# A change to a kernel

A Trainium2 kernel in raw Bass. Each change is traced through the code before it is run; then its result is given, and at the end why.

## The inputs

From the reference program:

~~~python
D_MODEL = 1024
BATCH = 1
SEQ = 512
DEPTH = 4
DEC_BATCH = 1
DEC_SEQ = 32
PAST_LEN = 256
CHUNK = 64
EPS = 1e-6
NEG_INF = -1e30
MIXER_PATTERN = ('gla', 'band_attn', 'rglru')
GLA_HEADS = 4
GLA_DK = D_MODEL // 2 // GLA_HEADS
GLA_DV = D_MODEL // GLA_HEADS
GLA_GATE_RANK = 16
GLA_GATE_TAU = 16.0
GLA_IN = 2 * GLA_HEADS * GLA_DK + 2 * GLA_HEADS * GLA_DV
ATT_HEADS = 16
ATT_DH = D_MODEL // ATT_HEADS
ATT_PREV_CHUNKS = 8
ATT_BAND = ATT_PREV_CHUNKS * CHUNK
ATT_MAX_REL = 128
LRU_WIDTH = ((4 * D_MODEL // 3 + 255) // 256) * 256
LRU_BLOCKS = 16
LRU_BLOCK = LRU_WIDTH // LRU_BLOCKS
CONV_WIDTH = 4
LRU_C = 8.0
D_FF = ((8 * D_MODEL // 3 + 255) // 256) * 256
kernel_name = 'hybrid_streaming_encoder_step'
~~~

The reference program's inputs, by name, type and shape:

~~~text
x_prompt: float32 [1, 512, 1024]
x_sample: float32 [1, 32, 1024]
state_l0_gla: float32 [1, 4, 128, 256]
cache_l1_k: float32 [1, 256, 16, 64]
cache_l1_v: float32 [1, 256, 16, 64]
state_l2_h: float32 [1, 1536]
state_l2_conv: float32 [1, 3, 1536]
state_l3_gla: float32 [1, 4, 128, 256]
l0_norm_mix: float32 [1024]
l0_gla_w_in: float32 [1024, 3072]
l0_gla_w_gate_a: float32 [1024, 16]
l0_gla_w_gate_b: float32 [16, 512]
l0_gla_b_gate: float32 [512]
l0_gla_head_norm: float32 [256]
l0_gla_w_out: float32 [1024, 1024]
l0_norm_ffn: float32 [1024]
l0_ffn_w_in: float32 [1024, 5632]
l0_ffn_w_out: float32 [2816, 1024]
l1_norm_mix: float32 [1024]
l1_att_w_qkv: float32 [1024, 3072]
l1_att_rel_bias: float32 [16, 257]
l1_att_w_out: float32 [1024, 1024]
l1_norm_ffn: float32 [1024]
l1_ffn_w_in: float32 [1024, 5632]
l1_ffn_w_out: float32 [2816, 1024]
l2_norm_mix: float32 [1024]
l2_lru_w_in: float32 [1024, 3072]
l2_lru_conv_w: float32 [4, 1536]
l2_lru_conv_b: float32 [1536]
l2_lru_w_rgate: float32 [16, 96, 96]
l2_lru_b_rgate: float32 [1536]
l2_lru_w_igate: float32 [16, 96, 96]
l2_lru_b_igate: float32 [1536]
l2_lru_lambda: float32 [1536]
l2_lru_w_out: float32 [1536, 1024]
l2_norm_ffn: float32 [1024]
l2_ffn_w_in: float32 [1024, 5632]
l2_ffn_w_out: float32 [2816, 1024]
l3_norm_mix: float32 [1024]
l3_gla_w_in: float32 [1024, 3072]
l3_gla_w_gate_a: float32 [1024, 16]
l3_gla_w_gate_b: float32 [16, 512]
l3_gla_b_gate: float32 [512]
l3_gla_head_norm: float32 [256]
l3_gla_w_out: float32 [1024, 1024]
l3_norm_ffn: float32 [1024]
l3_ffn_w_in: float32 [1024, 5632]
l3_ffn_w_out: float32 [2816, 1024]
final_norm: float32 [1024]
~~~

## The kernel

This version passes the check below. Parts that the changes do not touch are left out, as marked.

~~~python
from contextlib import ExitStack
import concourse.bass as bass
from concourse import mybir
F32 = mybir.dt.float32
F32R = mybir.dt.float32r
U32 = mybir.dt.uint32
ALU = mybir.AluOpType
ACT = mybir.ActivationFunctionType
AX = mybir.AxisListType
ds = bass.ds
P = 128
D_MODEL, SEQ, DEC_SEQ, PAST = 1024, 512, 32, 256
TOK = SEQ + DEC_SEQ
HALF = TOK // 2
XT = D_MODEL // P
# ... lines 16 to 37 left out
LRU_W, LRU_BLK, CONV_W, LRU_C = 1536, 96, 4, 8.0
# ... lines 39 to 69 left out
FT = D_FF // P
FH = FT // 2
KMAX = 12
KQ = XT // 2
UP_PAIRS = ("CCSSSSSSSSS", "SSSSSSSSSSS")
# ... lines 75 to 80 stand in the diff
         ("l0_gla_head_norm", VT), ("l3_gla_head_norm", VT)]
VEC_B = [("l2_lru_conv_b", LT), ("l2_lru_b_rgate", LT), ("l2_lru_b_igate", LT), ("l2_lru_lambda", LT),
# ... lines 83 to 85 left out
    at, out = 0, {}
# ... lines 87 to 97 left out
    at, base = 0, {}
# ... lines 99 to 106 left out
def up_plan(layers):
    number, buffer, h_count, n = {}, {}, {}, 0
    for i in range(layers):
        for hf in range(2):
            run = 0
            for u, kind in enumerate(up_kinds(i, hf, layers)):
                h_count[i, hf, u] = max(h_count.values(), default=0) + (kind == "S")
                run = run + 1 if kind == "S" else 0
# ... lines 115 to 120 stand in the diff
    s_no, s_buf, h_no = up_plan(layers)
    b_no = {at: n for n, at in enumerate(at for at in s_no if s_buf[at] == "B")}
# ... lines 123 to 130 left out
    last = layers - 1
    ctx = ExitStack()
    with ctx:
        def sb(name, shape, dt=F32, c=ctx):
            return c.enter_context(nc.sbuf_tensor(name, shape, dt))
# ... lines 136 to 142 stand in the diff
        w_his, w_los = sb("w_hi", [P, 2 * KMAX + KQ, P], F32R), sb("w_lo", [P, 2 * KMAX + KQ, P], F32R)
        w_hi, w_lo = ([t[:, s * (KMAX + KQ):s * (KMAX + KQ) + KMAX, :] for s in range(2)] for t in (w_his, w_los))
        ident = sb("ident", [P, P])
# ... lines 146 to 156 left out
        rstd = sb("rstd", [P, TOK])
# ... lines 158 to 173 left out
        def make_ffn(a):
            with ExitStack() as c:
                sb("ffn_front0", [P, FH - 4, TOK], F32, c)
# ... lines 177 to 185 stand in the diff
        def make_gla(a):
            b = {n: a("gla_" + n, [P, TOK]) for n in
# ... lines 188 to 200 left out
                b["on"] = sb("gla_on", [P, XT, TOK], F32, c)
# ... lines 202 to 230 left out
        ST, FF, GL, AT, LR, EN = (with_region(m) for m in
                                  (make_start, make_ffn, make_gla, make_att, make_lru, make_end))
        slot = [ctx.enter_context(nc.psum_tensor(f"slot{s}", [P, 2, 512], F32)) for s in range(2)]
        aux = [ctx.enter_context(nc.psum_tensor(f"aux{i}", [P, 2, 512], F32)) for i in range(2)]
        A0, A1, A2, A3 = (aux[i // 2][:, i % 2, :] for i in range(4))
        def halves(ap):
            return ap.rearrange("p (a n) -> p a n", a=2)
        def one(t, m, cols=slice(0, TOK), rows=slice(0, P)):
            return t[rows, ds(m, 1), cols].rearrange("p a n -> p (a n)")
# ... lines 240 to 246 left out
        s_raw = [sem(f"raw_in{s}") for s in range(2)]
        s_mid, s_bm = sem("gla_mid"), sem("gla_b_from_mid")
        s_hi, s_lo, s_mm, s_free = sem("w_hi"), sem("w_lo"), sem("block_done"), sem("block_read")
        s_xt, s_x0, s_xhi, s_xlo = sem("x_turned"), sem("x_start"), sem("xg_hi"), sem("xg_lo")
        s_xsq, s_xad, s_sq = sem("x_square"), sem("square_added"), sem("squares_summed")
        s_st1, s_rms, s_inv, s_st2, s_rstd = (sem(n) for n in ("mean_mm", "rms", "inv_rms", "inv_spread", "inv_ready"))
# ... lines 253 to 260 stand in the diff
        s_asm = sem("gla_sample_scores")
        s_gbh, s_gbl = (sem("gla_" + n) for n in ("gate_b_then_low_hi", "gate_b_then_low_lo"))
        s_at0, s_sin, s_sout, s_hst, s_hrt, s_hn, s_on, s_yv, s_yhi, s_ylo = (sem("gla_" + n) for n in (
# ... lines 264 to 275 left out
        s_lyv, s_lyhi, s_lylo, s_tlm, s_tlr, s_tlo, s_le, s_l = (sem("lru_" + n) for n in (
            "y", "y_hi", "y_lo", "tail_turned", "tail_rows", "tail_out", "lam_exp", "lam"))
        s_xf, s_ym, s_ye, s_yd, s_ya, s_yo = (sem(n) for n in (
# ... lines 279 to 285 stand in the diff
        END_BANKS = ((A3, A2), (A0, A1))
        END_PARTS = ((slice(2 * P, TOK), (2, 3, QT)), (slice(0, 2 * P), (0, 1)))
# ... lines 288 to 318 left out
        def norm_after(i, what):
            if what == "mix_out":
                return f"l{i}_norm_ffn"
            return f"l{i + 1}_norm_mix" if i < last else "final_norm"
        def norm_no(i, name):
            if name == "mix_out":
                return stat_of[i, "ffn"]
            return stat_of[i + 1, "mix"] if i < last else stat_of["final"]
        def next_k(i, name):
            if name == "down0" and up_kinds(i, 1, layers)[0] == "S":
                return "seven"
            n = ORDER.index(name) + 1
            if n < len(ORDER):
                return {"mix_out": MIX_OUT_K[MIXERS[i]], "up0": XT, "down0": FH, "up1": XT, "down1": FH}[ORDER[n]]
            if i == last:
                return None
            return "low" if MIXERS[i + 1] == "gla" else XT
        def split_tiles(i, name):
# ... lines 337 to 346 stand in the diff
            return t[:, at:at + KQ, :].rearrange("p k n -> p (k n)")
        def tiles8(t, at):
            return t[:, at:at + 2 * KQ, :].rearrange("p (a k) n -> p a (k n)", k=KQ)
        def tiles_apart(t, at):
            return t[:, at:at + 3 * KQ, :].rearrange("p (a k) n -> p a (k n)", k=KQ)[:, 0:3:2, :]
        def one4(t, q):
            return t[:, :, ds(q, 1), :].rearrange("p a k n -> p a (k n)")
        def w_raw(at):
            if s_buf[at] == "B":
                return FF["raw_b"], 0, KQ
            return (raws, 0, KMAX) if pair_at(*at) % 2 == 0 else (raws, KMAX, 0)
# ... lines 358 to 360 left out
        def raw_apart(at):
            r, _, rest = w_raw(at)
            return tiles_apart(r, rest)
# ... lines 364 to 372 left out
        def low_part(par, n, tiles=None):
# ... lines 374 to 380 left out
        def _(sp):
# ... lines 382 to 409 left out
            def load(b, par, src, kt, free=None):
                if not (isinstance(b, int) and b < 2):
                    sp.wait_ge(*(free or (s_lo, b - 1)))
                sp.dma_start(raw[par][:, 0:kt, :], src).then_inc(s_raw[par], 16)
# ... lines 414 to 428 left out
            for i in range(layers):
# ... lines 430 to 532 left out
                for hf in range(2):
# ... lines 534 to 549 left out
                    def down_load(m2, free=None):
                        for j in range(2):
                            load(b0 + m2 * 2 + j, (b0 + j) % 2,
# ... lines 553 to 560 stand in the diff
            sp.wait_ge(s_ya, 1)
            sp.dma_start(y_rows[:, 3:4, :], EN["rows"][:, 3:4, :]).then_inc(s_yo, 16)
# ... lines 563 to 568 left out
        def _(act):
# ... lines 570 to 582 left out
            def xg_split(m, norm):
                act.activation(one(xg_hi, m), one(x, m), ACT.Copy, scale=gain(norm, m)).then_inc(s_xhi, 1)
# ... lines 585 to 647 left out
            def decay_abs():
# ... lines 649 to 652 left out
                act.activation(lam_t[0][:, :], lam_t[0][:, :], ACT.Exp, scale=-1.0).then_inc(s_le, 1)
            def gla(i, b0):
                gl = gla_no[i]
                def gate(h):
# ... lines 657 to 666 stand in the diff
                    act.wait_ge(s_bm, q + 1)
                    act.wait_ge(s_qe, q)
# ... lines 669 to 980 left out
            def project_out(i, name, b0, kt):
# ... lines 982 to 1005 left out
                else:
                    with act.Fori(1, XT // 2 - 1) as m2:
                        two(m2, kt)
                two(XT // 2 - 1, next_k(i, name))
            def raw_used(at, b):
                if s_buf[at] == "B":
                    for par in range(2):
                        raw_off[par] -= 16
                else:
                    raw_off[1 - b % 2] += 16
            def raw_landed(at, b):
                if s_buf[at] == "B":
                    act.wait_ge(s_rawb, 48 * (b_no[at] + 1))
# ... lines 1019 to 1021 left out
            def hi_sums(at, b, prev):
                act.wait_ge(s_ws, 3 * s_no[at] + 1)
                act.wait_ge(s_mm, b - 1)
                act.activation(tiles8(w_his, w_slots(b % 2)[0]), tiles8(FF["s"], 0), ACT.Copy).then_inc(s_wh, 1)
            def hi_a11(at, b, prev):
                raw_landed(at, b)
                if prev == "S":
                    act.wait_ge(s_pr, 4 * s_no[at] - 2)
                else:
                    act.wait_ge(s_mm, b)
                act.activation(tiles4(w_his, w_slots(b % 2)[4]), raw4(at, 1), ACT.Copy).then_inc(s_wh, 1)
            def hi_more_sums(at, b, prev):
                act.wait_ge(s_ws, 3 * s_no[at] + 3)
                if prev == "S":
                    act.wait_ge(s_pr, 4 * s_no[at] - 1)
                else:
                    act.wait_ge(s_mm, b - 1)
# ... lines 1039 to 1056 stand in the diff
                else:
                    act.wait_ge(s_free, pair_at(i, hf, u) + 1)
                act.activation(FF["g"], FF["g"], ACT.Silu).then_inc(s_sg, 1)
            def h_high(i, hf, u, kinds):
                if kinds[u] == "S":
                    act.wait_ge(s_h, h_no[i, hf, u])
                else:
                    act.wait_ge(s_free, pair_at(i, hf, u) + 2)
                act.activation(one(FF["h_hi"], u), FF["u"], ACT.Copy).then_inc(s_hhi, 1)
# ... lines 1066 to 1079 stand in the diff
                    silu(i, hf, u, kinds)
                h_high(i, hf, u, kinds)
# ... lines 1082 to 1120 left out
            for i in range(layers):
# ... lines 1122 to 1124 left out
                for hf in range(2):
                    b0, q0, kinds = base[i, f"up{hf}"], (2 * i + hf) * FH, up_kinds(i, hf, layers)
                    for u in range(FH):
                        up_window(i, hf, u, kinds)
# ... lines 1129 to 1136 stand in the diff
                act.wait_ge(s_ea, c + 1)
                act.wait_ge(s_xad, XT - 3 + (XT - 2) * n)
                act.activation(sq_x[1][:, cols], one(x, XT - 1, cols), ACT.Square).then_inc(s_esq, 1)
                act.wait_ge(s_ym, XT - 2)
                act.activation(EN["xf"][1][:, cols], one(x, XT - 1, cols), ACT.Copy,
                               scale=gain("final_norm", XT - 1)).then_inc(s_exf, 1)
# ... lines 1143 to 1153 left out
        def _(dve):
# ... lines 1155 to 1172 left out
            def last_square(k):
                dve.wait_ge(s_xsq, XT * k)
                dve.wait_ge(s_xad, (XT - 2) * k)
                dve.tensor_tensor(sq_sum[:, :], sq_sum[:, :], sq_x[(XT - 1) % 2][:, :], ALU.add).then_inc(s_sq, 1)
            def xg_split(m, norm, u):
                dve.wait_ge(s_xhi, u + 1)
                dve.scalar_tensor_tensor(one(xg_lo, m), one(x, m), gain(norm, m), one(xg_hi, m).bitcast(F32),
                                         ALU.mult, ALU.subtract).then_inc(s_xlo, 1)
# ... lines 1181 to 1363 left out
                    dve.scalar_tensor_tensor(GL["on"][:, 2 * h + j, :], GL["o"][:, j, :], vec_a[:, hn + j:hn + j + 1],
                                             GL["inv"][:, :], ALU.mult, ALU.mult).then_inc(s_on, 1)
# ... lines 1366 to 1419 left out
                dve.tensor_tensor(GL["low"][mid, :], GL["low_in"][mid, :], GL["low"][mid, :].bitcast(F32),
                                  ALU.subtract).then_inc(s_gbl, 1)
# ... lines 1422 to 1644 left out
                def add(n):
                    m = LRU_OUT[n][0]
                    dve.wait_ge(s_mm, out + n + 1)
                    dve.tensor_tensor(halves(one(x, m)), slot[(out + n) % 2][:, :, 0:HALF], halves(one(x, m)),
                                      ALU.add).then_inc(s_free, 1)
# ... lines 1650 to 1696 left out
            def project_out(i, name, b0, kt):
# ... lines 1698 to 1726 left out
                two(XT // 2 - 1, next_k(i, name))
            raw_off = [0, 0]
            def raw_used(at, b):
                if s_buf[at] == "B":
                    for par in range(2):
                        raw_off[par] -= 16
                else:
                    raw_off[1 - b % 2] += 16
            def raw_landed(at, b):
                if s_buf[at] == "B":
                    dve.wait_ge(s_rawb, 48 * (b_no[at] + 1))
# ... lines 1738 to 1740 left out
            def w_sums(at, b):
                (r, first, rest), s, n, to = w_raw(at), FF["s"], 3 * s_no[at], sum_at(b % 2)
                raw_landed(at, b)
                dve.tensor_tensor(tiles8(s, to[0]), tiles8(r, rest), tiles4(r, first).unsqueeze(1).broadcast_to([P, 2, KQ * P]),
                                  ALU.add).then_inc(s_ws, 1)
                dve.wait_ge(s_ws, n + 1)
                dve.tensor_tensor(tiles4(s, to[2]), tiles4(s, to[0]), raw4(at, 1), ALU.add).then_inc(s_ws, 1)
                dve.wait_ge(s_ws, n + 2)
                dve.tensor_tensor(tiles4(s, to[3]), tiles4(s, to[2]), raw4(at, 2), ALU.add).then_inc(s_ws, 1)
            def lo_sums(at, b):
                to = w_slots(b % 2)[0]
                dve.wait_ge(s_wh, 3 * s_no[at] + 1)
                dve.tensor_tensor(tiles8(w_los, to), tiles8(FF["s"], 0), tiles8(w_his, to).bitcast(F32),
                                  ALU.subtract).then_inc(s_wl, 1)
            def lo_a11(at, b, n):
                to = w_slots(b % 2)[4]
                dve.wait_ge(s_wh, 3 * s_no[at] + n)
                dve.tensor_tensor(tiles4(w_los, to), raw4(at, 1), tiles4(w_his, to).bitcast(F32),
                                  ALU.subtract).then_inc(s_wl, 1)
            def lo_more_sums(at, b, n):
                to = min(w_slots(b % 2)[2:4])
                dve.wait_ge(s_wh, 3 * s_no[at] + n)
# ... lines 1763 to 1780 stand in the diff
                dve.wait_ge(s_hlo, (2 * at[0] + at[1]) * FH + at[2])
                if at[2] == 0:
                    dve.wait_ge(s_xd, XT * (2 * at[0] + 1))
                cd = up_banks(at[1], at[2], p0)[0]
# ... lines 1785 to 1795 left out
            def product(i, hf, u, kinds):
# ... lines 1797 to 1801 left out
                else:
                    dve.wait_ge(s_mm, b + 2)
                    dve.tensor_tensor(FF["y"][:, 2:4, :], up_banks(hf, u, p0)[1][:, :, 0:HALF], FF["y"][:, 0:2, :],
                                      ALU.mult).then_inc(s_free, 1)
            def h_low(i, hf, u):
# ... lines 1807 to 1818 stand in the diff
                dve.scalar_tensor_tensor(tq[:, 2, :], xq[:, 3, :], -1.0, tq[:, 0, :], ALU.mult, ALU.subtract).then_inc(s_tdve, 1)
# ... lines 1820 to 1826 stand in the diff
                at, b, p0 = (i, hf, u), pair_at(i, hf, u), pair_at(i, hf, u) % 2
                if kinds[u] == "S":
# ... lines 1829 to 1893 left out
            for i in range(layers):
# ... lines 1895 to 1897 left out
                for hf in range(2):
                    b0, q0, kinds = base[i, f"up{hf}"], (2 * i + hf) * FH, up_kinds(i, hf, layers)
                    for u in range(FH):
                        up_window(i, hf, u, kinds)
# ... lines 1902 to 1909 stand in the diff
                rows = slice(at, at + in_.shape[0])
# ... lines 1911 to 2372 left out
            def seven_products(i, hf, u, b):
# ... lines 2374 to 2376 left out
                def times(to, w_at, hi, lo, start, stop, low_ready):
# ... lines 2378 to 2382 left out
                    for k in range(KQ):
                        ins = pe.matmul(to, w_los[:, w_at + k, :], hi(k), start=False, stop=(stop and k == KQ - 1),
                                        skip_group_check=True)
# ... lines 2386 to 2388 left out
                def from_x(k0, half):
                    cols = slice(half * HALF, (half + 1) * HALF)
# ... lines 2391 to 2397 stand in the diff
                times(d_, at[1], *from_t(1), True, True, (s_wl, 3 * n + 1)).then_inc(s_pr, 1)
                pe.wait_ge(s_wh, third)
                times(b_, at[2], *from_t(2), True, True, (s_wl, third)).then_inc(s_mm, 1)
                pe.wait_ge(s_wh, 3 * n + 3)
                times(a, at[4], *from_x(0, 0), True, True, (s_wl, 3 * n + 3)).then_inc(s_pr, 1)
                pe.wait_ge(s_out7, 5 * n + 1)
                times(c, at[3], *from_x(KQ, 1), False, True, (s_wl, 3 * n + 3)).then_inc(s_pr, 1)
                pe.wait_ge(s_hi, b + 2)
# ... lines 2406 to 2411 stand in the diff
                    mm_block(b0, p0, kt, hi, lo, ready=ready, free=free)
                    whole_block(b0 + 1, 1 - p0, kt, hi, lo, free=free)
                with pe.Fori(1, XT // 2) as m2:
                    whole_block(b0 + m2 * 2, p0, kt, hi, lo)
                    whole_block(b0 + m2 * 2 + 1, 1 - p0, kt, hi, lo)
            for i in range(layers):
# ... lines 2418 to 2422 left out
                for hf in range(2):
                    b0 = base[i, f"up{hf}"]
                    kinds = up_kinds(i, hf, layers)
                    for u, kind in enumerate(kinds):
# ... lines 2427 to 2433 left out
                        else:
                            for j, bank in enumerate(up_banks(hf, u, b0 % 2)):
                                whole_block(b + j, (b0 + j) % 2, XT, xg_hi, xg_lo, bank=bank,
                                            free=b + j - 1 if hf == 0 and u == 1 else b - 2)
# ... lines 2438 to 2443 stand in the diff
        def _(pool):
# ... lines 2445 to 2464 left out
                def add(m, par):
                    pool.wait_ge(s_xsq, m + (XT * (k - 1) + 1))
                    if m > 1:
                        pool.wait_ge(s_xad, m + ((XT - 2) * (k - 1) - 1))
                    pool.tensor_tensor(sq_sum[:, :], sq_sum[:, :], sq_x[par][:, :], ALU.add).then_inc(s_xad, 1)
# ... lines 2470 to 2511 left out
            def lru(i, b0):
# ... lines 2513 to 2545 left out
                for n in range(XT * LRU_BLOCKS + LRU_PERIOD):
# ... lines 2547 to 2555 stand in the diff
         (1, LRU_W), (1, CPAD, LRU_W), (1, LRU_W), (1, CPAD, LRU_W), (1, 4, 128, 256), (1, 4, 128, 256)]
# ... lines 2557 to 2574 left out
~~~

## The check

Each version is built for the chip and then run in the instruction-level simulator with its race detector on. The run must end, and the outputs must be finite and agree with the reference within bounds. A version can fail by a data race, a semaphore race, a deadlock, NaN or inf, wrong values, a read of memory that it has not written, or a refusal by the build. The simulator fills memory that was never written with NaN and refuses most reads of bytes that still belong to an earlier tile. The race detector takes semaphore waits and drains, with what follows from them, as order. Queue order serves between TensorE's matmuls and transposes, except in the row-tile case below; on another engine it does not order a compute instruction's write after an earlier compute instruction's read, whatever the distance. It also counts as data races, when nothing orders them, two engines on one PSUM bank and 32-partition quadrant, reads included; two matmuls from different row tiles of one tiling mode into one bank and quadrant; and two Pool instructions in which different Q7 cores both read or both write the same 16 partitions, the cores being counted from each operand's start partition. A wait on an engine's compute instruction covers its earlier compute instructions. Most reads of SBUF or PSUM bytes last written under another tensor's name are refused, padding included.

## Change 1, to the kernel above

~~~diff
--- before.py
+++ after.py
@@ -75,6 +75,9 @@
 LAST_PAIRS = "SSSSSSSSSSS"
 T_X_AT, T_HI_AT = (1, 2, 5, 6), (3, 4, 7, 8)
 T_SUM_AT, T_LO_AT = (0, 3, 8, 11), (7, 8, 15, 16)
+H_SUM_AT, T_DVE, T_ACT = (0, 3, 7, 11), 32, 12
+DOWN_PAIRS = (3, 5)
+KX = FH - XT
 VEC_A = [("l0_norm_mix", XT), ("l0_norm_ffn", XT), ("l1_norm_mix", XT), ("l1_norm_ffn", XT),
          ("l2_norm_mix", XT), ("l2_norm_ffn", XT), ("l3_norm_mix", XT), ("l3_norm_ffn", XT),
          ("final_norm", XT), ("l0_gla_b_gate", 4), ("l3_gla_b_gate", 4),
@@ -115,6 +118,9 @@
                 if run:
                     number[i, hf, u], buffer[i, hf, u] = n, "BA"[(run - 1) % 2]
                     n += 1
+        for j in range(len(DOWN_PAIRS) if i < layers - 1 else 0):
+            number[i, "down", j], buffer[i, "down", j] = n, "BA"[j % 2]
+            n += 1
     return number, buffer, h_count
 def encoder_step(nc, d, o, layers=4):
     base, total_blocks = schedule(layers)
@@ -136,7 +142,13 @@
         def sem(name):
             return ctx.enter_context(nc.semaphore(name))
         x = sb("x", [P, XT, TOK])
+        with ExitStack() as front:
+            sb("xg_hi_front", [P, (XT - 2) * TOK + 2 * KX * P], F32, front)
+            down_v = sb("down_v", [P, HALF], F32, front)
         xg_hi = sb("xg_hi", [P, XT, TOK], F32R)
+        with ExitStack() as front:
+            sb("xg_lo_front", [P, (XT - 2) * TOK + 2 * KX * P], F32, front)
+            down_u2 = sb("down_u2", [P, HALF], F32, front)
         xg_lo = sb("xg_lo", [P, XT, TOK], F32R)
         raws = sb("raw", [P, 2 * KMAX, P])
         raw = [raws[:, s * KMAX:(s + 1) * KMAX, :] for s in range(2)]
@@ -177,9 +189,11 @@
                 xq = [sb(f"ffn_xq{n}", [P, 4, HALF], F32, c) for n in range(2)]
                 sb("ffn_front1", [P, FH - 4, TOK], F32, c)
                 tq = [sb(f"ffn_tq{n}", [P, 4, HALF], F32, c) for n in range(2)]
+                sb("ffn_front2", [P, 4 * HALF], F32, c)
+                hq, hs = (sb(n, [P, 4, KQ, HALF], F32, c) for n in ("ffn_h_whole", "ffn_h_sums"))
             b = dict(h_hi=a("h_hi", [P, FH, TOK], F32R), h_lo=a("h_lo", [P, FH, TOK], F32R), y=a("ffn_y", [P, 4, HALF]),
                      t_hi=a("ffn_t_hi", [P, 4, KQ, HALF], F32R), t_lo=a("ffn_t_lo", [P, 4, KQ, HALF], F32R),
-                     raw_b=a("ffn_raw_b", [P, 2 * XT, P]), s=a("ffn_w_sums", [P, 4 * KQ, P]), xq=xq, tq=tq)
+                     raw_b=a("ffn_raw_b", [P, 2 * XT, P]), s=a("ffn_w_sums", [P, 4 * KQ, P]), xq=xq, tq=tq, hq=hq, hs=hs)
             b["g"] = b["y"][:, 0:2, :].rearrange("p a n -> p (a n)")
             b["u"] = b["y"][:, 2:4, :].rearrange("p a n -> p (a n)")
             return b
@@ -253,8 +267,8 @@
         s_sg, s_h, s_hhi, s_hlo = sem("ffn_silu"), sem("ffn_h"), sem("h_hi"), sem("h_lo")
         s_rawb, s_ws, s_wh, s_wl, s_pr = (sem("seven_" + n) for n in ("raw_b_in", "w_sums", "w_hi", "w_lo", "product"))
         s_out7, s_dcp, s_tact, s_tdve, s_xd = sem("seven_summed"), sem("seven_d_b_copied"), sem("t_act"), sem("t_dve"), sem("x_from_scaled")
-        s_wb, s_gm, s_z, s_abs, s_exp, s_ln, s_mn, s_g, s_b, s_e, s_df, s_ekd = (sem("gla_" + n) for n in (
-            "gate_b_in", "gate_mm", "z", "abs", "exp", "ln", "min", "g", "cumsum", "exps", "diff", "exp_kd"))
+        s_wb, s_gm, s_z, s_ez, s_ln, s_mn, s_g, s_b, s_e, s_df, s_ekd = (sem("gla_" + n) for n in (
+            "gate_b_in", "gate_mm", "z", "abs_then_exp", "ln", "min", "g", "cumsum", "exps", "diff", "exp_kd"))
         s_qe, s_ke, s_kd, s_vtm, s_vte, s_kdm, s_kde, s_atm, s_ate, s_um, s_s, s_om, s_oe, s_sil = (sem("gla_" + n) for n in (
             "qe", "ke", "kd", "v_turned", "v_rows", "kd_turned", "kd_rows", "scores", "masked", "outer", "state",
             "o_mm", "o_read", "silu"))
@@ -279,7 +293,7 @@
             "end_x_gain", "end_turned", "end_rows", "end_scaled_dve", "end_scaled_act", "y_out"))
         s_eh, s_ea, s_esq, s_exf, s_esum, s_est, s_erms, s_einv, s_etn = (sem("end_part_" + n) for n in (
             "mm", "x", "square", "x_gain", "squares_summed", "mean_mm", "rms", "inv_rms", "turned"))
-        s_hp = sem("head_square")
+        s_hp, s_hx = sem("head_square"), sem("down_h_whole")
         def one3(t, n, a, b, parts=slice(0, P)):
             return t[parts, ds(n, 1), a:b].rearrange("p a n -> p (a n)")
         ORDER = ["mix_in", "mix_out", "up0", "down0", "up1", "down1"]
@@ -337,10 +351,16 @@
             return XT * (1 + 2 * i + (name == "down1"))
         v_sum, u2_sum = sq_x[0][:, 0:HALF], sq_x[1][:, 0:HALF]
         def up_banks(hf, u, p0):
-            pair = aux if u % 2 == 0 and (hf or u) else slot
+            pair = aux if hf != "down" and u % 2 == 0 and (hf or u) else slot
             return pair[p0], pair[1 - p0]
         def pair_at(i, hf, u):
+            if hf == "down":
+                return base[i, "down1"] + DOWN_PAIRS[u]
             return base[i, f"up{hf}"] + 2 * u
+        def extra_raw(p0):
+            return raw[p0][:, KQ:KQ + 2 * KX, :].rearrange("p (k a) n -> p k a n", a=2)
+        def extra(t):
+            return t[:, XT - 2:XT, :].rearrange("p a n -> p (a n)")[:, 0:2 * KX * P].rearrange("p (a k n) -> p a k n", a=2, k=KX)
         def w_slots(p0):
             return ((0, 4, 8, 12, 20, 16, 24), (20, 24, 16, 12, 4, 0, 8))[p0]
         def tiles4(t, at):
@@ -553,8 +573,33 @@
                                  wo[:, hf * FH:(hf + 1) * FH, ds(m2 * (2 * P) + j * P, P)], FH, free=None if j else free)
                     after = after_seven(i, hf, FH)
                     down_load(0, after and after[0])
-                    with sp.Fori(1, XT // 2) as m2:
-                        down_load(m2)
+                    if hf == 0 or i == last:
+                        with sp.Fori(1, XT // 2) as m2:
+                            down_load(m2)
+                        continue
+                    def wo_tiles(k0, k1, m, n=1):
+                        return wo[:, FH + k0:FH + k1, m * P:(m + n) * P]
+                    def pair_load(j):
+                        at = (i, "down", j)
+                        b, p1, m = pair_at(*at), pair_at(*at) % 2, DOWN_PAIRS[j]
+                        (into, first, rest) = w_raw(at)
+                        here, there = (s_rawb, s_rawb) if s_buf[at] == "B" else (s_raw[p1], s_raw[1 - p1])
+                        sp.dma_start(into[:, first:first + KQ, :], wo_tiles(0, KQ, m + 1)).then_inc(here, 16)
+                        sp.dma_start(into[:, rest:rest + KQ, :], wo_tiles(KQ, XT, m + 1)).then_inc(there, 16)
+                        sp.dma_start(into[:, rest + KQ:rest + 3 * KQ, :], wo_tiles(0, XT, m)).then_inc(there, 16)
+                    def extra_load(j):
+                        p1, m = pair_at(i, "down", j) % 2, DOWN_PAIRS[j]
+                        sp.dma_start(extra_raw(p1).rearrange("p k a n -> p k (a n)"), wo_tiles(XT, FH, m, 2)).then_inc(s_raw[p1], 16)
+                    sp.wait_ge(s_lo, b0)
+                    pair_load(0)
+                    load(b0 + 2, b0 % 2, wo_tiles(0, FH, 2), FH)
+                    sp.wait_ge(s_lo, b0 + 2)
+                    extra_load(0)
+                    sp.wait_ge(s_lo, b0 + 4)
+                    pair_load(1)
+                    sp.wait_ge(s_ws, 3 * s_no[i, "down", 1] + 1)
+                    extra_load(1)
+                    load(b0 + 7, (b0 + 7) % 2, wo_tiles(0, FH, XT - 1), FH, free=(s_lo, b0 + 7))
             y_rows = o[0].rearrange("a (t p) n -> (a p) t n", p=P)
             sp.wait_ge(s_yd, 1)
             sp.dma_start(y_rows[:, 2:3, :], EN["rows"][:, 2:3, :]).then_inc(s_yo, 16)
@@ -657,10 +702,10 @@
                     q = h + 4 * gl
                     act.wait_ge(s_z, q + 1)
                     act.wait_ge(s_g, q)
-                    act.activation(GL["ez"][:, :], GL["z"][:, :], ACT.Abs).then_inc(s_abs, 1)
-                    act.wait_ge(s_abs, q + 1)
-                    act.activation(GL["ez"][:, :], GL["ez"][:, :], ACT.Exp, scale=-1.0).then_inc(s_exp, 1)
-                    act.wait_ge(s_exp, q + 1)
+                    act.activation(GL["ez"][:, :], GL["z"][:, :], ACT.Abs).then_inc(s_ez, 1)
+                    act.wait_ge(s_ez, 2 * q + 1)
+                    act.activation(GL["ez"][:, :], GL["ez"][:, :], ACT.Exp, scale=-1.0).then_inc(s_ez, 1)
+                    act.wait_ge(s_ez, 2 * q + 2)
                     act.activation(GL["ez"][:, :], GL["ez"][:, :], ACT.Ln, bias=1.0).then_inc(s_ln, 1)
                 def decays(h):
                     q, dec = h + 4 * gl, GL["dec"][h % 2]
@@ -1039,18 +1084,67 @@
                 act.activation(tiles8(w_his, min(w_slots(b % 2)[2:4])), tiles8(FF["s"], 2 * KQ), ACT.Copy).then_inc(s_wh, 1)
             def hi_rest(at, b):
                 act.wait_ge(s_mm, b)
-                act.activation(tiles_apart(w_his, w_slots(b % 2)[5]), raw_apart(at), ACT.Copy).then_inc(s_hi, 2)
+                act.activation(tiles_apart(w_his, w_slots(b % 2)[5]), raw_apart(at), ACT.Copy).then_inc(s_hi, 1 if at[1] == "down" else 2)
                 raw_used(at, b)
+            def hi_extra(at, b):
+                p1, second = b % 2, at[2] > 0
+                act.wait_ge(s_raw[p1], (b - p1) * 8 + (16 + raw_off[p1]))
+                if second:
+                    act.wait_ge(s_mm, b)
+                act.activation(extra(xg_hi)[:, 0, :, :], extra_raw(p1)[:, :, 0, :], ACT.Copy)
+                act.activation(extra(xg_hi)[:, 1, :, :], extra_raw(p1)[:, :, 1, :], ACT.Copy, scale=-1.0).then_inc(s_hi, 1)
+            def t_half(i, q):
+                act.wait_ge(s_tdve, T_DVE * i + 16 + H_SUM_AT[q] + 3)
+                act.activation(one4(FF["t_hi"], q), one4(FF["hs"], q), ACT.Copy).then_inc(s_tact, 1)
+            def project_seven(i, b0):
+                p0 = b0 % 2
+                b3 = b0 + DOWN_PAIRS[0]
+                one_at, two_at = (i, "down", 0), (i, "down", 1)
+                def x_ready(m):
+                    act.wait_ge(s_xd, XT * (2 * i + 1) + m + 1)
+                    x_square(norm_no(i, "down1"), m, m % 2, first=(m == 0))
+                    xg_split(m, norm_after(i, "down1"))
+                split(b0 + 1, 1 - p0, FH)
+                t_half(i, 0)
+                t_half(i, 1)
+                split(b0 + 2, p0, FH)
+                x_ready(0)
+                t_half(i, 2)
+                t_half(i, 3)
+                hi_sums(one_at, b3, None)
+                hi_more_sums(one_at, b3, None)
+                hi_extra(one_at, b3)
+                x_ready(1)
+                hi_a11(one_at, b3, None)
+                hi_rest(one_at, b3)
+                x_ready(2)
+                copy_product(one_at, b3 % 2, "d")
+                copy_product(one_at, b3 % 2, "b")
+                hi_sums(two_at, b3 + 2, "S")
+                hi_a11(two_at, b3 + 2, "S")
+                hi_more_sums(two_at, b3 + 2, "S")
+                hi_rest(two_at, b3 + 2)
+                hi_extra(two_at, b3 + 2)
+                copy_product(two_at, b3 % 2, "d")
+                copy_product(two_at, b3 % 2, "b")
+                x_ready(3)
+                x_ready(4)
+                split(b0 + 7, 1 - p0, FH)
+                split(b0 + 8, p0, next_k(i, "down1"))
+                x_ready(5)
+                x_ready(6)
+                x_ready(7)
             def copy_product(at, p0, which):
                 n = s_no[at]
+                v_to, u2_to = (down_v[:, :], down_u2[:, :]) if at[1] == "down" else (v_sum, u2_sum)
                 if which == "d":
                     act.wait_ge(s_pr, 4 * n + 1)
                     if n:
                         act.wait_ge(s_out7, 5 * n)
-                    act.activation(v_sum, up_banks(at[1], at[2], p0)[0][:, 1, 0:HALF], ACT.Copy).then_inc(s_dcp, 1)
+                    act.activation(v_to, up_banks(at[1], at[2], p0)[0][:, 1, 0:HALF], ACT.Copy).then_inc(s_dcp, 1)
                 else:
                     act.wait_ge(s_mm, pair_at(*at) + 1)
-                    act.activation(u2_sum, up_banks(at[1], at[2], p0)[1][:, 1, 0:HALF], ACT.Copy).then_inc(s_dcp, 1)
+                    act.activation(u2_to, up_banks(at[1], at[2], p0)[1][:, 1, 0:HALF], ACT.Copy).then_inc(s_dcp, 1)
             def silu(i, hf, u, kinds):
                 if kinds[u] == "S":
                     act.wait_ge(s_out7, 5 * s_no[i, hf, u] + 4)
@@ -1066,14 +1160,14 @@
             def t_x(i, q):
                 norm, xq = f"l{i}_norm_ffn", FF["xq"][q % 2]
                 if q >= 2:
-                    act.wait_ge(s_tdve, 16 * i + T_SUM_AT[q - 2] + 3)
+                    act.wait_ge(s_tdve, T_DVE * i + T_SUM_AT[q - 2] + 3)
                 elif i:
-                    act.wait_ge(s_tdve, 16 * i)
+                    act.wait_ge(s_tdve, T_DVE * i)
                 act.activation(xq[:, 0:2, :].rearrange("p a n -> p (a n)"), one(x, q), ACT.Copy, scale=gain(norm, q))
                 act.activation(xq[:, 2:4, :].rearrange("p a n -> p (a n)"), one(x, q + KQ), ACT.Copy,
                                scale=gain(norm, q + KQ)).then_inc(s_tact, 1)
             def t_high(i, q):
-                act.wait_ge(s_tdve, 16 * i + T_SUM_AT[q] + 3)
+                act.wait_ge(s_tdve, T_DVE * i + T_SUM_AT[q] + 3)
                 act.activation(one4(FF["t_hi"], q), FF["tq"][q % 2][:, :, :], ACT.Copy).then_inc(s_tact, 1)
             def finish(i, hf, u, kinds):
                 if kinds[u] == "S":
@@ -1129,8 +1223,10 @@
                     finish(i, hf, FH - 1, kinds)
                     if i == last and hf == 1:
                         last_project(i, base[i, "down1"], FH)
+                    elif hf:
+                        project_seven(i, base[i, "down1"])
                     else:
-                        project_out(i, f"down{hf}", base[i, f"down{hf}"], FH)
+                        project_out(i, "down0", base[i, "down0"], FH)
             n, y_rows = stat_of["final"] - 1, o[0].rearrange("a (t p) n -> (a p) t n", p=P)
             for c, (cols, tiles) in enumerate(END_PARTS):
                 t = tiles[1]
@@ -1763,18 +1859,124 @@
                 dve.tensor_tensor(tiles8(w_los, to), tiles8(FF["s"], 2 * KQ), tiles8(w_his, to).bitcast(F32),
                                   ALU.subtract).then_inc(s_wl, 1)
             def lo_rest(at, b):
-                to = w_slots(b % 2)[5]
-                dve.wait_ge(s_hi, b + 2)
+                to, inc = w_slots(b % 2)[5], 1 if at[1] == "down" else 2
+                dve.wait_ge(s_hi, b + 1 if at[1:] == ("down", 1) else b + 2)
                 dve.tensor_tensor(tiles_apart(w_los, to), raw_apart(at), tiles_apart(w_his, to).bitcast(F32),
-                                  ALU.subtract).then_inc(s_lo, 2)
+                                  ALU.subtract).then_inc(s_lo, inc)
                 raw_used(at, b)
+            def lo_extra(at, b):
+                p1 = b % 2
+                dve.wait_ge(s_hi, b + 2 if at[2] else b + 1)
+                dve.tensor_tensor(extra(xg_lo)[:, 0, :, :], extra_raw(p1)[:, :, 0, :], extra(xg_hi)[:, 0, :, :].bitcast(F32),
+                                  ALU.subtract)
+                dve.scalar_tensor_tensor(extra(xg_lo)[:, 1, :, :], extra_raw(p1)[:, :, 1, :], -1.0,
+                                         extra(xg_hi)[:, 1, :, :].bitcast(F32), ALU.mult, ALU.subtract).then_inc(s_lo, 1)
             def c_plus_d(at, p0):
                 dve.wait_ge(s_dcp, 2 * s_no[at] + 1)
-                dve.tensor_tensor(v_sum, up_banks(at[1], at[2], p0)[0][:, 0, 0:HALF], v_sum, ALU.add).then_inc(s_out7, 1)
+                v = down_v[:, :] if at[1] == "down" else v_sum
+                dve.tensor_tensor(v, up_banks(at[1], at[2], p0)[0][:, 0, 0:HALF], v, ALU.add).then_inc(s_out7, 1)
             def a_plus_b(at, p0):
                 dve.wait_ge(s_pr, 4 * s_no[at] + 2)
                 dve.wait_ge(s_dcp, 2 * s_no[at] + 2)
-                dve.tensor_tensor(u2_sum, up_banks(at[1], at[2], p0)[1][:, 0, 0:HALF], u2_sum, ALU.add).then_inc(s_out7, 1)
+                u2 = down_u2[:, :] if at[1] == "down" else u2_sum
+                dve.tensor_tensor(u2, up_banks(at[1], at[2], p0)[1][:, 0, 0:HALF], u2, ALU.add).then_inc(s_out7, 1)
+            def down_middle(at, b):
+                n, cd = s_no[at], up_banks(at[1], at[2], b % 2)[0]
+                dve.wait_ge(s_pr, 4 * n + 4)
+                dve.wait_ge(s_out7, 5 * n + 2)
+                dve.wait_ge(s_xd, XT * (2 * at[0] + 1) + DOWN_PAIRS[at[2]])
+                dve.tensor_tensor(FF["y"][:, 1:3, :], cd[:, :, 0:HALF], down_u2[:, :].unsqueeze(1).broadcast_to([P, 2, HALF]),
+                                  ALU.add).then_inc(s_free, 1)
+                dve.tensor_tensor(down_v[:, :], down_v[:, :], down_u2[:, :], ALU.add).then_inc(s_out7, 1)
+                dve.wait_ge(s_free, b + 1)
+                dve.tensor_tensor(FF["y"][:, 1, :], FF["y"][:, 1, :], rstd[:, HALF:TOK], ALU.mult)
+            def down_ends(at, b):
+                n, ab = s_no[at], up_banks(at[1], at[2], b % 2)[1]
+                dve.wait_ge(s_mm, b + 2)
+                dve.wait_ge(s_out7, 5 * n + 3)
+                dve.tensor_tensor(FF["y"][:, 3, :], ab[:, 1, 0:HALF], down_v[:, :], ALU.add).then_inc(s_out7, 1)
+                dve.tensor_tensor(FF["y"][:, 0, :], ab[:, 0, 0:HALF], rstd[:, 0:HALF], ALU.mult).then_inc(s_free, 1)
+                dve.wait_ge(s_out7, 5 * n + 4)
+                dve.tensor_tensor(FF["y"][:, 2:4, :], FF["y"][:, 2:4, :], halves(rstd[:, :]), ALU.mult).then_inc(s_out7, 1)
+            def down_adds(at, b):
+                m = DOWN_PAIRS[at[2]]
+                dve.wait_ge(s_free, b + 2)
+                dve.tensor_tensor(one(x, m), FF["g"], one(x, m), ALU.add).then_inc(s_xd, 1)
+                dve.wait_ge(s_out7, 5 * s_no[at] + 5)
+                dve.tensor_tensor(one(x, m + 1), one(x, m + 1), FF["u"], ALU.subtract).then_inc(s_xd, 1)
+            def h_sum(i, q):
+                at, hq, tq = T_DVE * i + 16 + H_SUM_AT[q], FF["hq"][:, :, q, :], FF["hs"][:, :, q, :]
+                dve.wait_ge(s_hx, XT * i + 2 * q + 2)
+                dve.tensor_tensor(tq[:, 0:2, :], hq[:, 0:4:3, :], hq[:, 1:2, :].broadcast_to([P, 2, HALF]),
+                                  ALU.subtract).then_inc(s_tdve, 1)
+                dve.wait_ge(s_tdve, at + 1)
+                dve.scalar_tensor_tensor(tq[:, 2, :], hq[:, 3, :], -1.0, tq[:, 0, :], ALU.mult, ALU.subtract).then_inc(s_tdve, 1)
+                dve.wait_ge(s_tdve, at + 2)
+                dve.scalar_tensor_tensor(tq[:, 3, :], tq[:, 2, :], -1.0, hq[:, 2, :], ALU.mult, ALU.subtract).then_inc(s_tdve, 1)
+            def h_sum_low(i, q):
+                dve.wait_ge(s_tact, T_ACT * i + 8 + q + 1)
+                dve.tensor_tensor(one4(FF["t_lo"], q), one4(FF["hs"], q), one4(FF["t_hi"], q).bitcast(F32),
+                                  ALU.subtract).then_inc(s_tdve, 1)
+            def project_seven(i, b0):
+                p0, norm = b0 % 2, norm_after(i, "down1")
+                b3 = b0 + DOWN_PAIRS[0]
+                one_at, two_at = (i, "down", 0), (i, "down", 1)
+                def add(m, b):
+                    dve.wait_ge(s_mm, b + 1)
+                    if m:
+                        dve.wait_ge(s_xd, XT * (2 * i + 1) + m)
+                    dve.tensor_tensor(FF["y"][:, 0:2, :], slot[b % 2][:, :, 0:HALF], halves(rstd[:, :]), ALU.mult).then_inc(s_free, 1)
+                    dve.wait_ge(s_free, b + 1)
+                    dve.tensor_tensor(one(x, m), FF["g"], one(x, m), ALU.add).then_inc(s_xd, 1)
+                def low(m):
+                    xg_split(m, norm, m + split_tiles(i, "down1"))
+                split(b0 + 1, 1 - p0, FH)
+                h_sum(i, 0)
+                h_sum(i, 1)
+                h_sum_low(i, 0)
+                add(0, b0)
+                split(b0 + 2, p0, FH)
+                h_sum(i, 2)
+                low(0)
+                h_sum_low(i, 1)
+                h_sum(i, 3)
+                h_sum_low(i, 2)
+                w_sums(one_at, b3)
+                h_sum_low(i, 3)
+                add(1, b0 + 1)
+                lo_sums(one_at, b3)
+                lo_more_sums(one_at, b3, 2)
+                lo_extra(one_at, b3)
+                low(1)
+                add(2, b0 + 2)
+                lo_a11(one_at, b3, 3)
+                lo_rest(one_at, b3)
+                low(2)
+                c_plus_d(one_at, b3 % 2)
+                a_plus_b(one_at, b3 % 2)
+                w_sums(two_at, b3 + 2)
+                lo_sums(two_at, b3 + 2)
+                lo_a11(two_at, b3 + 2, 2)
+                lo_more_sums(two_at, b3 + 2, 3)
+                down_middle(one_at, b3)
+                down_ends(one_at, b3)
+                lo_rest(two_at, b3 + 2)
+                lo_extra(two_at, b3 + 2)
+                down_adds(one_at, b3)
+                c_plus_d(two_at, b3 % 2)
+                low(3)
+                low(4)
+                a_plus_b(two_at, b3 % 2)
+                split(b0 + 7, 1 - p0, FH)
+                down_middle(two_at, b3 + 2)
+                down_ends(two_at, b3 + 2)
+                down_adds(two_at, b3 + 2)
+                split(b0 + 8, p0, next_k(i, "down1"))
+                low(5)
+                low(6)
+                add(7, b0 + 7)
+                last_square(norm_no(i, "down1"))
+                low(7)
             def c_d_added(at, p0):
                 dve.wait_ge(s_pr, 4 * s_no[at] + 4)
                 dve.wait_ge(s_out7, 5 * s_no[at] + 2)
@@ -1807,12 +2009,12 @@
                 dve.wait_ge(s_hhi, (2 * i + hf) * FH + u + 1)
                 dve.tensor_tensor(one(FF["h_lo"], u), FF["u"], one(FF["h_hi"], u).bitcast(F32), ALU.subtract).then_inc(s_hlo, 1)
             def t_sum(i, q):
-                at, xq, tq = 16 * i + T_SUM_AT[q], FF["xq"][q % 2], FF["tq"][q % 2]
-                dve.wait_ge(s_tact, 8 * i + T_X_AT[q])
+                at, xq, tq = T_DVE * i + T_SUM_AT[q], FF["xq"][q % 2], FF["tq"][q % 2]
+                dve.wait_ge(s_tact, T_ACT * i + T_X_AT[q])
                 if q >= 2:
-                    dve.wait_ge(s_tdve, 16 * i + T_LO_AT[q - 2])
+                    dve.wait_ge(s_tdve, T_DVE * i + T_LO_AT[q - 2])
                 elif i:
-                    dve.wait_ge(s_tdve, 16 * i)
+                    dve.wait_ge(s_tdve, T_DVE * i)
                 dve.tensor_tensor(tq[:, 0:2, :], xq[:, 0:4:3, :], xq[:, 1:2, :].broadcast_to([P, 2, HALF]),
                                   ALU.subtract).then_inc(s_tdve, 1)
                 dve.wait_ge(s_tdve, at + 1)
@@ -1820,7 +2022,7 @@
                 dve.wait_ge(s_tdve, at + 2)
                 dve.scalar_tensor_tensor(tq[:, 3, :], tq[:, 2, :], -1.0, xq[:, 2, :], ALU.mult, ALU.subtract).then_inc(s_tdve, 1)
             def t_low(i, q):
-                dve.wait_ge(s_tact, 8 * i + T_HI_AT[q])
+                dve.wait_ge(s_tact, T_ACT * i + T_HI_AT[q])
                 dve.tensor_tensor(one4(FF["t_lo"], q), FF["tq"][q % 2][:, :, :], one4(FF["t_hi"], q).bitcast(F32),
                                   ALU.subtract).then_inc(s_tdve, 1)
             def finish(i, hf, u, kinds):
@@ -1902,8 +2104,10 @@
                     finish(i, hf, FH - 1, kinds)
                     if i == last and hf == 1:
                         last_project(i, base[i, "down1"], FH)
+                    elif hf:
+                        project_seven(i, base[i, "down1"])
                     else:
-                        project_out(i, f"down{hf}", base[i, f"down{hf}"], FH)
+                        project_out(i, "down0", base[i, "down0"], FH)
         @block.tensor
         def _(pe):
             def turn(out, in_, at=0):
@@ -2391,7 +2595,7 @@
                     return (lambda k: xg_hi[:, k0 + k, cols]), (lambda k: xg_lo[:, k0 + k, cols])
                 a11_second = u > 0 and up_kinds(i, hf, layers)[u - 1] == "S"
                 pe.wait_ge(s_free, b - 2)
-                pe.wait_ge(s_tdve, 16 * (i + 1))
+                pe.wait_ge(s_tdve, T_DVE * i + 16)
                 third = 3 * n + (3 if a11_second else 2)
                 pe.wait_ge(s_wh, 3 * n + 1)
                 times(c, at[0], *from_t(0), True, True, (s_wl, 3 * n + 1))
@@ -2406,6 +2610,63 @@
                 times(d_, at[5], *from_t(3), False, True, (s_lo, b + 2)).then_inc(s_pr, 1)
                 pe.wait_ge(s_out7, 5 * n + 2)
                 times(a, at[6], *from_x(KQ, 0), False, True, (s_lo, b + 2)).then_inc(s_mm, 1)
+            def seven_of_down(i, j):
+                at, h_hi, h_lo = (i, "down", j), FF["h_hi"], FF["h_lo"]
+                n, b = s_no[at], pair_at(*at)
+                (cd, ab), slots = up_banks("down", j, b % 2), w_slots(b % 2)
+                c, d_, a, b_ = cd[:, 0, 0:HALF], cd[:, 1, 0:HALF], ab[:, 0, 0:HALF], ab[:, 1, 0:HALF]
+                def times(to, w_at, hi, lo, start, low_ready):
+                    for k in range(KQ):
+                        pe.matmul(to, w_his[:, w_at + k, :], hi(k), start=(start and k == 0), stop=False, skip_group_check=True)
+                    for k in range(KQ):
+                        pe.matmul(to, w_his[:, w_at + k, :], lo(k), start=False, stop=False, skip_group_check=True)
+                    pe.wait_ge(*low_ready)
+                    for k in range(KQ):
+                        ins = pe.matmul(to, w_los[:, w_at + k, :], hi(k), start=False, stop=(start and k == KQ - 1),
+                                        skip_group_check=True)
+                    return ins
+                def of_t(s):
+                    return (lambda k: FF["t_hi"][:, s, k, :]), (lambda k: FF["t_lo"][:, s, k, :])
+                def of_h(k0, half):
+                    cols = slice(half * HALF, (half + 1) * HALF)
+                    return (lambda k: h_hi[:, k0 + k, cols]), (lambda k: h_lo[:, k0 + k, cols])
+                def rest_of(to, which, half, start):
+                    hi, lo = of_h(XT, half)
+                    for t, of, first in ((xg_hi, hi, True), (xg_hi, lo, False), (xg_lo, hi, False)):
+                        for k in range(KX):
+                            ins = pe.matmul(to, extra(t)[:, which, k, :], of(k), start=(start and first and k == 0),
+                                            stop=(t is xg_lo and k == KX - 1), skip_group_check=True)
+                    return ins
+                third = 3 * n + (3 if j else 2)
+                pe.wait_ge(s_free, b - 1)
+                pe.wait_ge(s_tdve, T_DVE * i + 32)
+                pe.wait_ge(s_wh, 3 * n + 1)
+                times(c, slots[0], *of_t(0), True, (s_wl, 3 * n + 1))
+                times(d_, slots[1], *of_t(1), True, (s_wl, 3 * n + 1)).then_inc(s_pr, 1)
+                pe.wait_ge(s_wh, third)
+                pe.wait_ge(s_free, b)
+                times(b_, slots[2], *of_t(2), True, (s_wl, third)).then_inc(s_mm, 1)
+                pe.wait_ge(s_wh, 3 * n + 3)
+                times(a, slots[4], *of_h(0, 0), True, (s_wl, 3 * n + 3)).then_inc(s_pr, 1)
+                pe.wait_ge(s_out7, 5 * n + 1)
+                times(c, slots[3], *of_h(KQ, 1), False, (s_wl, 3 * n + 3)).then_inc(s_pr, 1)
+                pe.wait_ge(s_hi, b + 2)
+                pe.wait_ge(s_lo, b + 2)
+                rest_of(c, 0, 1, False)
+                times(d_, slots[5], *of_t(3), False, (s_lo, b + 2))
+                rest_of(d_, 1, 0, False).then_inc(s_pr, 1)
+                pe.wait_ge(s_out7, 5 * n + 2)
+                times(a, slots[6], *of_h(KQ, 0), False, (s_lo, b + 2))
+                rest_of(a, 0, 0, False)
+                rest_of(b_, 1, 1, True).then_inc(s_mm, 1)
+            def project_seven(i, b0, ready):
+                p0, hi, lo = b0 % 2, FF["h_hi"], FF["h_lo"]
+                mm_block(b0, p0, FH, hi, lo, ready=ready, free=b0 - 2)
+                whole_block(b0 + 1, 1 - p0, FH, hi, lo, free=b0 - 2)
+                whole_block(b0 + 2, p0, FH, hi, lo)
+                seven_of_down(i, 0)
+                seven_of_down(i, 1)
+                whole_block(b0 + 7, 1 - p0, FH, hi, lo)
             def project_out(b0, kt, hi, lo, ready, free=None):
                 p0 = b0 % 2
                 if ready:
@@ -2438,6 +2699,8 @@
                     q0 = (2 * i + hf) * FH
                     if i == last and hf == 1:
                         last_project(base[i, "down1"], q0)
+                    elif hf:
+                        project_seven(i, base[i, "down1"], (s_hlo, lambda n: q0 + n + 1))
                     else:
                         project_out(base[i, f"down{hf}"], FH, FF["h_hi"], FF["h_lo"], (s_hlo, lambda n: q0 + n + 1), base[i, f"down{hf}"] - 2)
         @block.gpsimd
@@ -2547,9 +2810,18 @@
                     for g, m in groups_at(n):
                         group_step(g, m)
                 return ((s_tlo, 64),)
+            def whole_h(i):
+                pool.wait_ge(s_pr, 4 * s_no[i, 1, FH - 1] + 4)
+                for q in range(KQ):
+                    for half, k in ((0, q), (2, q + KQ)):
+                        pool.wait_ge(s_hlo, (2 * i + 1) * FH + k + 1)
+                        pool.tensor_tensor(FF["hq"][:, half:half + 2, q, :], halves(one(FF["h_hi"], k)).bitcast(F32),
+                                           halves(one(FF["h_lo"], k)).bitcast(F32), ALU.add).then_inc(s_hx, 1)
             for i in range(layers):
                 stored = {"gla": gla, "att": attention, "lru": lru}[MIXERS[i]](i, base[i, "mix_in"])
                 x_norm_sum(norm_no(i, "mix_out"), stored)
+                if i < last:
+                    whole_h(i)
                 x_norm_sum(norm_no(i, "down1"))
 _OUTS = [(1, SEQ, D_MODEL), (1, DEC_SEQ, D_MODEL), (1, 4, 128, 256), (1, 4, 128, 256),
          (1, SEQ, ATT_HEADS, ATT_DH), (1, SEQ, ATT_HEADS, ATT_DH), (1, DEC_SEQ, ATT_HEADS, ATT_DH), (1, DEC_SEQ, ATT_HEADS, ATT_DH),
~~~

### Trace

**Step 1. Hunks in order.**
- Constants: `H_SUM_AT`, `T_DVE` 32, `T_ACT` 12, `DOWN_PAIRS` (3, 5), `KX = FH - XT`.
- `up_plan`: two "down" entries per non-last layer, buffers B then A.
- SBUF: `down_v` under `xg_hi`, `down_u2` under `xg_lo`; `hq`, `hs` over FFN space.
- Semaphores: `s_abs` and `s_exp` merged into `s_ez`; new `s_hx`.
- Helpers: `up_banks`, `pair_at`, `extra_raw`, `extra`.
- SP: `pair_load`, `extra_load`, last load of block b0+7, on `s_rawb` and `s_raw`.
- ACT: gate on `s_ez`; `hi_rest` increment, `hi_extra`, `t_half`, `project_seven`, `copy_product`, `T_DVE` scaling.
- DVE: `lo_rest`, `lo_extra`, sums, `down_middle`, `down_ends`, `down_adds`, `h_sum`, `project_seven`.
- PE: `seven_of_down`, `project_seven`.
- Pool: `whole_h`.

**Step 2. Constants and shapes.** `D_FF` is 2816, so FT = 22, FH = 11, XT = 8, KQ = 4, KX = 3. `extra_raw(p)` is tiles 4 to 9 of `raw[p]`, six tiles. In `w_raw`, an even pair on A has first at 0..3 and rest at 12..23; the extra at 4..9 is clear of both. An odd pair has first at 12..15, rest at 0..11 and extra at 16..21, also clear.

**Step 3. The overlay in the xg tiles.** `extra(xg_hi)` covers 2·3·128 = 768 elements from the start of tile 6. `down_v` starts at exactly 768 and takes 272, ending at 1040, within 2·544 = 1088. The two do not overlap. Could `hi_extra(one_at)` overwrite xg while the up pairs still read it? ACT ran `hi_sums(one_at, b3, None)` first, with `act.wait_ge(s_mm, b - 1)`, i.e. b0+2, so PE is past all up blocks. `x_ready(6)` waits for `s_xd` of XT*(2i+1)+7, which comes after the second pair's adds, hence after its last `s_mm`. Those tiles are free by then.

**Step 4. The gate's merged semaphore.** Per q, Abs raises `s_ez` to 2q+1 and Exp to 2q+2. The waits `2 * q + 1` and `2 * q + 2` match, one engine increments, and each wait precedes the next increment.

**Step 5. The T counters.** DVE gives per layer 16 from the x sums, then: sum0 0..3, sum1 3..6, low0 7, sum2 7..10, low1 11, sum3 11..14, low2 15, low3 16. The starts are 0, 3, 7, 11, equal to `H_SUM_AT`; 32 in all. ACT gives 8+4 = 12. `h_sum` waits for `s_hx` at 2q+2, two Pool increments per q, 8 a layer.

**Step 6. `s_hi` and `s_lo`.** Pair one on ACT: `hi_extra` takes `s_hi` to b+1, then `hi_rest` to b+2. DVE `lo_extra` waits b+1 for j = 0 and `lo_rest` b+2. Pair two is reversed: `hi_rest` b+1, `hi_extra` b+2, with the matching waits in `lo_rest` and `lo_extra`. PE waits for b+2 on both. SP's `s_lo` waits of b0, b0+2, b0+4 and b0+7 can be reached: splits 0 to 2 give b0+3, pair one b0+5, pair two b0+7.

**Step 7. The `s_raw` ledger.** Let p1 = (b0+3) % 2 and b3 = b0+3. Suppose that before the pairs `s_raw[p1]` is C = (b3-p1)*8 + X, with X = `raw_off[p1]`. This is the convention that `(b - p1) * 8 + (16 + raw_off[p1])` expresses.

The DMAs that increment `s_raw[p1]` are:
- `pair_load(0)`, buffer B: all three go to `s_rawb`, nothing here.
- `extra_load(0)`: +16, to C+16.
- `pair_load(1)`, buffer A, first part, `here` = `s_raw[p1]`: to C+32.
- `extra_load(1)`: to C+48.
- `load(b0 + 7, (b0 + 7) % 2, ...)`, parity p1: to C+64.

**Step 8. Do the waits follow it?** `hi_extra(one_at, b3)` runs before `raw_used`, so it waits C+16: right. Then `hi_rest` calls `raw_used`, branch B: `raw_off[par] -= 16` for both, so the offset is X-16. Nobody adds the 16 that `extra_load(0)` brought. `raw_used` is printed whole on both engines and the diff does not touch it; neither `hi_extra`, `lo_extra` nor either `project_seven` changes `raw_off`.

**Step 9. Pair two.** b = b3+2. The convention for its first part gives (b3+2-p1)*8 + 16 + X - 16 = C+16. The DMA that fills the first four tiles brings C+32. The value C+16 was reached by `extra_load(0)`, long before. The last lines of `raw_landed` for buffer A are left out, but they must use this offset, since `raw_used` maintains it for them. For parity 1-p1 the result is C'+32, which both `there` DMAs must meet, so that half is right. Whether it also shows the first part landed is left open here: the Trainium skill's page on DMA states that completion is not FIFO per issuing engine and that a DMA's data is landed only at its full increment.

**Step 10. The printed wait.** `hi_extra(two_at, b3 + 2)` comes after `hi_rest`, whose A branch does `raw_off[1 - b % 2] += 16`, the other parity. Its own wait is therefore again C+16, while `extra_load(1)` finishes at C+48. Does anything else order it? `act.wait_ge(s_mm, b)` concerns PE only. SP issues `extra_load(1)` after `s_ws` reaches 3n+1; ACT passed waits on `s_ws` too, but these prove at most that the DMA may have been issued, not that it landed. ACT reads `extra_raw(p1)` while the DMA may write it. This wait is fully visible, and the race exists whatever the hidden lines hold.

**Step 11. Onward.** `split(b0 + 7, 1 - p0, FH)` by the same convention waits (b3+4-p1)*8 + 16 + X - 16 = C+32, against C+64 needed. The block could then be read before its load, so stale weights and wrong sums could follow. Later layers carry the deficit of 32. A semaphore race is possible as well, but it follows from the same missing order.

**Step 12. Remaining places.** `down_middle`, `down_ends`: `s_out7` gives 5 per pair (two sums, then 3, 4, 5), and the waits agree. `FF["y"][:, 1, :]` is rewritten without an increment, but `down_adds` waits for `s_free` b+2, from a later DVE instruction, which covers it. PSUM: down pairs use `slot` only, and PE waits for `s_free` b-1 and b before the two banks. Pool reads only SBUF in `whole_h`.

**Step 13. Weighing.** The extra loads add 16 each to `s_raw[p1]` and no offset accounts for them. The first consequence is an unordered DMA write against a DVE or ACT read of `raw` in the first layer's second down pair. It is present on every schedule for the detector. Wrong values would come after, with block b0+7. No deadlock is expected, as the waits are too low and never too high. The forecast is a data race.

Verdict before the run: it fails with a data race (chance of passing: 4 in 100).

### Result

The version failed with a data race.

~~~text
RaceCondition: Single-core race (core 0)
READ(raw) without proper synchronization with prior op WRITE(raw) that updates raw_in0 to 720, but this READ only waited on raw_in0 >= 704. The prior op is SDMA packets on HWDGE queue of SP (qSPDynamicHW) engines 0,1,2,3,4,5,6,7,8,9,10,11,12,13,14,15 (#153 on engine 0).
Prior Instruction I-304 :  SP DMACopy wait:S[seven_w_sums]>=64 out=[dt.float32@raw_set+512:[[3072, 128], [256, 3], [1, 256]]] in=[dt.float32@in_l0_ffn_w_out_dram_set+2491008:[[1024, 128], [131072, 3], [1, 256]]] queue=qSPDynamicHW mode=Copy oob_is_err=True cce_op=AluOpType.bypass single_packet=False ant_dge_precooked=True  update:S[raw_in0]+=16
Current Instruction I-2080 : ACT Activation wait:S[block_done]>=90 out=[dt.float32r@xg_hi_set+3264:[[4352, 128], [1, 384]]] in=[dt.float32@raw_set+512:[[3072, 128], [256, 3], [1, 128]], 0, 1, 0] func=ActivationFunctionType.Copy 
~~~

## Trying a fix

Steps 7 to 10 found it. I-304 is `extra_load(1)`, taking `raw_in0` to 720; I-2080 is `hi_extra(two_at, 90)`, whose own wait is 688. The reported 704 likely comes through `raw_landed`. The repair must count each extra load in `raw_off` on both engines.

~~~diff
--- before.py
+++ after.py
@@ -1089,5 +1089,6 @@
             def hi_extra(at, b):
                 p1, second = b % 2, at[2] > 0
-                act.wait_ge(s_raw[p1], (b - p1) * 8 + (16 + raw_off[p1]))
+                raw_off[p1] += 16
+                act.wait_ge(s_raw[p1], (b - p1) * 8 + ((16 if second else 0) + raw_off[p1]))
                 if second:
                     act.wait_ge(s_mm, b)
@@ -1867,4 +1868,5 @@
             def lo_extra(at, b):
                 p1 = b % 2
+                raw_off[p1] += 16
                 dve.wait_ge(s_hi, b + 2 if at[2] else b + 1)
                 dve.tensor_tensor(extra(xg_lo)[:, 0, :, :], extra_raw(p1)[:, :, 0, :], extra(xg_hi)[:, 0, :, :].bitcast(F32),
~~~

In layer 0 the two `hi_extra` waits become 688 and 720, the pair between them likely waits for 704 and block b0+7 for 736, matching the four DMAs. Both engines count alike, and later layers carry no deficit. No wait exceeds what SP has brought, so a deadlock is unlikely. The main risk is a second fault hidden by the first, in the new PSUM or overlay traffic, or a left-out wait with another convention. Chance of passing: 82 in 100.

The patched version passed the check.

The pass confirms that the extra loads were missing from the ledger; the patched version was not run on a chip. It cures the fault: ACT now waits for 720, an order the read needs, and nothing of the change is given up. "must count each extra load in `raw_off`" is too strong: larger counts in the waits would also serve. The 704 and 736 rest on left-out lines. "The reported 704 likely comes through `raw_landed`" is not confirmed by them: if `raw_landed` uses the printed offset and waits for 704 on this semaphore with the patch, it waited for 688 there without it, so the source of the credited 704 stays open. DVE's hunk was not tested alone.

## Why change 1 failed

A wait at a running offset shows by itself that its DMA has landed only if the count it asks for takes in every DMA on that semaphore before it; the rule is the checker's, and the Trainium skill's page on DMA agrees that only the full increment shows landed data. Before the change `raw_used` balanced every load that departed from one per block. `lo_extra` has no `s_raw` wait: `s_hi` orders it behind ACT. A chip could read stale weights too; not run.

The trace in hindsight. The forecast before the run was right. Steps 7, 8 and 10 decided it, and step 10 named the very pair reported.

Step 9 rests on left-out lines: "they must use this offset" and its C+16 for pair two's first part. The message's credited 704 equals C+32, so an earlier wait may have been enough there; that stays open. Step 10's C+16 follows from the printed formula, though the message credits more. Its "the race exists whatever the hidden lines hold" is too strong: `hi_a11(two_at, b3 + 2, "S")` calls `raw_landed` on ACT before the read, and a wait for 720 in its left-out lines would have ordered it.

Step 11's second fault holds by the convention: block b0+7 would ask 704 against 736. By the same convention the patched version does not have it. The result settles that the first read in `hi_extra(two_at, 90)` is unordered; stale sums were not run.

To carry over. When a change adds DMAs to a semaphore whose waits come from a running offset, write out the count after every DMA and recompute each later wait, including blocks the change only moves.
